# A change to a kernel

A Trainium2 kernel in raw Bass. Each change is traced through the code before it is run; then its result is given, and at the end why.

## The inputs

From the reference program:

~~~python
D_MODEL = 1024
BATCH = 1
SEQ = 256
DEPTH = 2
HEAD_DIM = 64
DIFF_HEADS = 4
FOX_HEADS = 8
DIFF_QK_WIDTH = 2 * DIFF_HEADS * HEAD_DIM
DIFF_V_WIDTH = DIFF_HEADS * 2 * HEAD_DIM
FOX_WIDTH = FOX_HEADS * HEAD_DIM
ROT_DIM = HEAD_DIM // 4
ROPE_THETA = 500000.0
Q_BLOCK = 128
N_GROUPS = 4
EXPERTS_PER_GROUP = 8
EXPERT_FF = 512
TOP_K_INNER = 2
EPS = 1e-6
SPLIT_SIZES = (DIFF_QK_WIDTH, DIFF_QK_WIDTH, DIFF_V_WIDTH, FOX_WIDTH, FOX_WIDTH, FOX_WIDTH, FOX_HEADS, 2 * D_MODEL)
IN_COLS = sum(SPLIT_SIZES)
kernel_name = "hybrid_diffattn_fox_hmoe_block"
_drawn_inputs = setup_inputs
def setup_inputs(seed: int = 0) -> dict:
    key = jax.random.key(seed)
    ks = jax.random.split(key, 26)
    f32 = jnp.float32
    L, D, d = DEPTH, D_MODEL, HEAD_DIM
    G, E, F = N_GROUPS, EXPERTS_PER_GROUP, EXPERT_FF
    def nrm(k, shape, scale):
        return jax.random.normal(k, shape, f32) * scale
    def gain(k, shape):
        return 1.0 + 0.05 * jax.random.normal(k, shape, f32)
    return {
        "x": jax.random.normal(ks[0], (BATCH, SEQ, D), f32),
        "positions": jnp.broadcast_to(jnp.arange(SEQ, dtype=jnp.int32), (BATCH, SEQ)),
        "ln1_g": gain(ks[1], (L, D)),
        "w_in": nrm(ks[2], (L, D, IN_COLS), D ** -0.5),
        "b_forget": 2.0 + 0.5 * jax.random.normal(ks[3], (L, FOX_HEADS), f32),
        "q_norm_diff_g": gain(ks[4], (L, d)),
        "k_norm_diff_g": gain(ks[5], (L, d)),
        "lam_q1": nrm(ks[6], (L, d), 0.1),
        "lam_k1": nrm(ks[7], (L, d), 0.1),
        "lam_q2": nrm(ks[8], (L, d), 0.1),
        "lam_k2": nrm(ks[9], (L, d), 0.1),
        "subln_g": gain(ks[10], (L, 2 * d)),
        "q_norm_fox_g": gain(ks[11], (L, d)),
        "k_norm_fox_g": gain(ks[12], (L, d)),
        "w_diff_out": nrm(ks[13], (L, DIFF_V_WIDTH, D), DIFF_V_WIDTH ** -0.5),
        "w_fox_out": nrm(ks[14], (L, FOX_WIDTH, D), FOX_WIDTH ** -0.5),
        "w_o": nrm(ks[15], (L, D, D), D ** -0.5),
        "ln2_g": gain(ks[16], (L, D)),
        "w_router_group": nrm(ks[17], (L, D, G), D ** -0.5),
        "b_router_group": nrm(ks[18], (L, G), 0.01),
        "w_router_expert": nrm(ks[19], (L, D, G * E), D ** -0.5),
        "b_router_expert": nrm(ks[20], (L, G * E), 0.01),
        "w_exp_gate": nrm(ks[21], (L, G, E, D, F), D ** -0.5),
        "w_exp_up": nrm(ks[22], (L, G, E, D, F), D ** -0.5),
        "w_exp_down": nrm(ks[23], (L, G, E, F, D), F ** -0.5),
    }
def setup_inputs(seed=0):
    import zlib
    import numpy as np
    out = dict(_drawn_inputs(seed))
    spreads = {}
    factors = {'lam_q2': 2.729, 'b_router_group': 3.937, 'b_router_expert': 3.041}
    for name, (base, spread) in spreads.items():
        noise = np.random.default_rng([zlib.crc32(name.encode()), seed]).standard_normal(out[name].shape)
        drawn = base * np.exp(spread * noise) if base else spread * noise
        out[name] = __import__('jax').numpy.asarray(drawn.astype(out[name].dtype))
    for name, factor in factors.items():
        out[name] = (out[name] * factor).astype(out[name].dtype)
    return out
~~~

## The kernel

This version passes the check below. Parts that the changes do not touch are left out, as marked.

~~~python
import math
from contextlib import ExitStack
import numpy as np
import concourse.bass as bass
from concourse import mybir
ALU = mybir.AluOpType
ACT = mybir.ActivationFunctionType
F32 = mybir.dt.float32
F32R = mybir.dt.float32r
I32 = mybir.dt.int32
AX = mybir.AxisListType
P = 128
D = 1024
T = 256
TT = T // P
L = 2
HD = 64
KD = D // P
DIFF = 4
FOX = 8
MAPS = 2 * DIFF + FOX
# ... lines 22 to 26 left out
G, EG = 4, 8
E = G * EG
FF = 512
KF = FF // P
NP = E // 2
CAP = 64
SCALE = HD ** -0.5
NEG = -1.0e30
SLOTS = 6
CHUNK = 4096
FZ = 6 * 512
AUG = HD + 2
FRONT = 14
DIFF_OUT, FOX_OUT, W_O = 10, 11, 12
SLOT_OF = [(n + 2) % 3 for n in range(FRONT)]
# ... lines 42 to 49 stand in the diff
STATS = [1, 1] + 4 * [TT * 8] + [TT * DIFF] + [1, 1]
NORM1, QK0, SUBLN, NORM2 = 0, 2, 6, 7
def last_unit(s):
    if s < 0 or s >= MAPS:
        return None
    if s < 2 * DIFF:
        return s // 2 if s % 2 else None
# ... lines 57 to 64 stand in the diff
                 lam_k2, subln_g, q_norm_fox_g, k_norm_fox_g, w_diff_out, w_fox_out, w_o, ln2_g, w_router_group,
                 b_router_group, w_router_expert, b_router_expert, w_exp_gate, w_exp_up, w_exp_down, out):
    with ExitStack() as ctx:
        def sb(name, shape, dt=F32):
            return ctx.enter_context(nc.sbuf_tensor(name, shape, dt))
        def sem(name):
            return ctx.enter_context(nc.semaphore(name))
        def sb_and_split(name, shape):
            at = -(-nc.sbuf_base // 32) * 32
            return sb(name, shape), nc.alloc_sbuf_tensor_at(name + "_split", shape, F32R, offset=at)
        ring, ring_split = sb_and_split("ring", [P, SLOTS, CHUNK])
        xr = sb("xr", [P, TT, D])
# ... lines 77 to 89 stand in the diff
                      for i in range(2)]
        merged_lo, merged_hi = gT_split[:, 0:KD, :], gT_split[:, KD:2 * KD, :]
        rows = qkf[:, 0:4 * 3 * P].rearrange("p (b n) -> p b n", b=4)
        dT = qkT[:, 0:4 * 2 * T].rearrange("p (b k t) -> p b k t", b=4, k=2)
# ... lines 94 to 99 stand in the diff
        act_gate = carve(1024, FF)
        hid = carve(1536, FF)
        hidT = carve(2048, FF).rearrange("p (f s) -> p f s", f=KF)
# ... lines 103 to 106 left out
        over_hid = gT[:, 0:4, :]
        over_act = gT[:, 4:8, :]
# ... lines 109 to 114 left out
        rank_w = sb("rank_w", [P, EG])
# ... lines 116 to 145 left out
        neg_max = sb("neg_max", [P, MAPS, 2])
        row_sum = sb("row_sum", [P, MAPS, 2])
        row_inv = sb("row_inv", [P, MAPS, 2])
        lg = sb("lg", [P, TT, G + E])
        r1 = sb("r1", [P, TT, 4])
# ... lines 151 to 156 stand in the diff
        gsel = sb("gsel", [P, TT, EG, G])
        chosen = sb("chosen", [P, TT, G, EG])
        gate = sb("gate", [P, TT, E])
        gate_over = sb("gate_over", [P, TT, E])
        place = sb("place", [P, TT, E])
# ... lines 162 to 164 left out
        ps = ctx.enter_context(nc.psum_tensor("ps", [P, 8, 512], F32))
        slot_full = [sem(f"slot_full{i}") for i in range(SLOTS)]
        angles_in, rows_in, x_loaded, params_in = sem("angles_in"), sem("rows_in"), sem("x_loaded"), sem("params_in")
        late_in = sem("late_in")
        w_hi, w_lo = sem("w_hi"), sem("w_lo")
        fz_w_hi, fz_w_lo = sem("fz_w_hi"), sem("fz_w_lo")
        consts_made, gains_psum, gains_sb = sem("consts_made"), sem("gains_psum"), sem("gains_sb")
        lam_sums, lam_exp, angles_ready, sincos_ready = sem("lam_sums"), sem("lam_exp"), sem("angles_ready"), sem("sincos_ready")
        meansq_ready, rstd_ready = sem("meansq_ready"), sem("rstd_ready")
        hn_ready, hT_psum, hT_act, hT_dve = sem("hn_ready"), sem("hT_psum"), sem("hT_act"), sem("hT_dve")
        h_hi_ready, h_lo_ready = sem("h_hi_ready"), sem("h_lo_ready")
        fz_psum, fz_bent, fz_ln, logf_ready = sem("fz_psum"), sem("fz_bent"), sem("fz_ln"), sem("logf_ready")
        logfT_psum, logf_sb, cum_psum = sem("logfT_psum"), sem("logf_sb"), sem("cum_psum")
        CUM = T + TT * FOX
        tok_psum, tok_sb, qk_ready = sem("tok_psum"), sem("tok_sb"), sem("qk_ready")
        qkT_psum, dT_sb, fT_sb = sem("qkT_psum"), sem("dT_sb"), sem("fT_sb")
        s_psum, max_ready, exp_done, p_ready = sem("s_psum"), sem("max_ready"), sem("exp_done"), sem("p_ready")
        pT_psum, pT_sb, pv_psum, pv_sb = sem("pT_psum"), sem("pT_sb"), sem("pv_psum"), sem("pv_sb")
        subln_ready = sem("subln_ready")
        gz_psum, gz_sb = sem("gz_psum"), sem("gz_sb")
        headT_psum, head_hi_ready, head_lo_ready = sem("headT_psum"), sem("head_hi_ready"), sem("head_lo_ready")
        y_psum, sum_ready, merged_hi_ready, merged_lo_ready, wo_psum = (sem("y_psum"), sem("sum_ready"),
                                                                       sem("merged_hi_ready"), sem("merged_lo_ready"), sem("wo_psum"))
        logits_psum, centred, route_exp, chosen_ready, pos_psum = sem("logits_psum"), sem("centred"), sem("route_exp"), sem("chosen_ready"), sem("pos_psum")
        pick_ready, gather_psum, gather_sb = sem("pick_ready"), sem("gather_psum"), sem("gather_sb")
        gu_psum, silu_done, hid_ready = sem("gu_psum"), sem("silu_done"), sem("hid_ready")
        down_psum, down_sb = sem("down_psum"), sem("down_sb")
        hidT_psum, hidT_sb = sem("hidT_psum"), sem("hidT_sb")
        pg_ready, spread_psum, spread_sb = sem("pg_ready"), sem("spread_psum"), sem("spread_sb")
        comb_psum, comb_added = sem("comb_psum"), sem("comb_added")
        ov_loaded, ov_gu, ov_silu, ov_hid, ov_down, ov_added = (sem("ov_loaded"), sem("ov_gu"), sem("ov_silu"),
# ... lines 196 to 208 stand in the diff
            return memory[:, s, :].rearrange("p (c n) -> p c n", c=KF)
        def part_of(memory, s, q, n):
            return memory[:, s, CHUNK // QUARTERS * q:CHUNK // QUARTERS * (q + n)]
        def front_used(l, n):
# ... lines 213 to 215 left out
                return gz_psum, l * 16 + 4 * (n - 5)
            if n < W_O:
# ... lines 218 to 224 stand in the diff
        @block.sync
        def _(sp):
            cols = [0, 512, 3 * 512, 4 * 512, 2 * 512, 5 * 512] + [FZ + FOX + 512 * j for j in range(4)]
            def load(dst, src, landed):
                sp.dma_start(dst, src).then_inc(landed, 16)
            def to_all(a):
                flat = a.rearrange("l n -> (l n)").unsqueeze(0)
                return flat.broadcast_to([P, flat.shape[1]]).rearrange("p (l n) -> p l n", l=L)
# ... lines 233 to 255 left out
            def front(l, first):
                for n in range(FRONT):
                    held = [m for m in range(n) if SLOT_OF[m] == SLOT_OF[n]]
                    if held:
                        sp.wait_ge(*front_used(l, held[-1]))
                    elif not first:
                        sp.wait_ge(*pair_used(l * NP - 1, PAIR_SLOT.index(SLOT_OF[n])))
                    dst = by_k(SLOT_OF[n])
                    if n < 10:
                        src = of_layer(w_in, l)[:, :, cols[n]:cols[n] + 512].rearrange("a (c p) n -> p (a c) n", p=P)
                    elif n < W_O:
                        dst = by_f(SLOT_OF[n])
                        src = of_layer([w_diff_out, w_fox_out][n - 10], l).rearrange("a (c p) n -> p (a c) n", p=P)
                    else:
                        h = 512 * (n - W_O)
                        src = of_layer(w_o, l)[:, :, h:h + 512].rearrange("a (c p) n -> p (a c) n", p=P)
                    sp.dma_start(dst, src).then_inc(slot_full[SLOT_OF[n]], 16)
                    if first and n == 0:
                        later_params()
                    if first and n == 2:
# ... lines 276 to 290 stand in the diff
                most = sp.value_load(flags[0:1, 0:1], min_val=0, max_val=T)
                before = sp.value_load(flags[0:1, 1:2], min_val=0, max_val=L)
                with sp.If(most > CAP):
                    def load_expert(e):
                        for i in range(3):
                            w = [w_exp_gate, w_exp_up, w_exp_down][i]
                            src = w[bass.ds(l * E + e, 1)].rearrange("a (c p) n -> p (a c) n", p=P)
                            sp.dma_start(by_k(i) if i < 2 else by_f(i), src).then_inc(ov_loaded, 16)
                    sp.wait_ge(down_psum, l * (2 * NP) + 2 * NP)
                    load_expert(0)
                    with sp.Fori(1, E) as e:
                        sp.wait_ge(ov_down, before * (4 * E) + 4 * e)
                        load_expert(e)
                    sp.wait_ge(ov_down, before * (4 * E) + 4 * E)
                    sp.sem_inc(ov_passed, 1)
# ... lines 306 to 311 left out
            sp.wait_ge(x_final, 1)
            sp.dma_start(out.rearrange("b (t p) d -> p (b t) d", p=P), xr[:, :, :]).then_inc(out_stored, 16)
            sp.wait_ge(out_stored, 16)
# ... lines 315 to 347 left out
        def _(act):
# ... lines 349 to 355 left out
            with act.Fori(0, L) as l:
                def split_hi(n, q, quarters):
                    if q == 0:
                        act.wait_ge(*front_full(l, n))
                        before = [m for m in range(n) if HI_SLOT[m] == HI_SLOT[n]]
                        if before:
                            act.wait_ge(*front_used(l, before[-1]))
                        elif n == W_O:
                            act.wait_ge(*front_used(l, 9))
                    act.activation(part_of(ring_split, HI_SLOT[n], q, quarters), part_of(ring, SLOT_OF[n], q, quarters),
                                   ACT.Copy).then_inc(w_hi, quarters)
# ... lines 367 to 379 left out
                split_hi(1, 2, 2)
                for j in range(6):
                    for t in range(TT):
                        act.wait_ge(tok_psum, l * 12 + 2 * j + t + 1)
                        src = ps[:, t, :]
                        if j < 2:
                            dst = qk_diff[:, j, t, :]
                        elif j < 4:
                            dst, src = qk_fox[:, j - 2, t, :, 0:HD], src.rearrange("p (m d) -> p m d", m=8)
# ... lines 389 to 397 stand in the diff
                        act.activation(fz_e[:, :], fz_e[:, :], ACT.Ln, bias=1.0).then_inc(fz_ln, 1)
                for m in range(FOX):
                    act.wait_ge(qkT_psum, l * 12 + 4 + m + 1)
                    act.activation(fT[0:AUG, m, :, :].rearrange("p k t -> p (k t)"), ps[0:AUG, 4 + m % 4, :],
                                   ACT.Copy).then_inc(fT_sb, 1)
                for s in range(MAPS + 2):
                    if s < MAPS:
                        buf = rows[:, s % 4, :]
                        act.wait_ge(max_ready, l * MAPS + s + 1)
# ... lines 407 to 411 left out
                        act.activation(gT[:, s, :], ps[:, s % 2, 0:T], ACT.Tanh, scale=0.5).then_inc(gz_sb, 1)
                    if s == MAPS:
# ... lines 414 to 418 left out
                    if u is not None:
                        act.wait_ge(pT_psum, l * UNITS + u + 1)
                        if u >= 2:
# ... lines 422 to 430 stand in the diff
                    act.activation(head_hi[:, 2 * b:2 * b + 2, :].rearrange("p c t -> p (c t)"), ps[:, 4 + b, :],
                                   ACT.Copy).then_inc(head_hi_ready, 1)
                split_hi(W_O, 2, 2)
                for b in range(4):
                    act.wait_ge(sum_ready, l * 4 + b + 1)
                    act.activation(merged_hi[:, 2 * b:2 * b + 2, :], gT[:, 2 * b:2 * b + 2, :],
                                   ACT.Copy).then_inc(merged_hi_ready, 1)
                    if b >= 2:
                        split_hi(W_O + 1, 2 * (b - 2), 2)
# ... lines 440 to 445 left out
                act.wait_ge(centred, l + 1)
# ... lines 447 to 453 stand in the diff
                    for h in range(2):
                        act.wait_ge(down_psum, 2 * r + (h + 1))
                        act.activation(down[:, 512 * h:512 * (h + 1)], ps[:, 4 + h, :], ACT.Copy).then_inc(down_sb, 1)
                with act.Fori(0, NP) as p:
                    pair(l * NP + p)
                most = act.value_load(flags[0:1, 0:1], min_val=0, max_val=T)
                before = act.value_load(flags[0:1, 1:2], min_val=0, max_val=L)
                with act.If(most > CAP):
                    with act.Fori(0, E) as e:
                        for f in range(KF):
                            act.wait_ge(ov_gu, before * (4 * E) + 4 * e + (f + 1))
                            act.activation(over_act[:, f, :], ps[:, f, 0:T], ACT.Silu).then_inc(ov_silu, 1)
        @block.vector
        def _(dve):
# ... lines 468 to 485 left out
            parts, rest = [], 2 * math.pi
# ... lines 487 to 503 left out
            dve.tensor_reduce(lam_s[:, :, :], lam_p[:, :, :, :], AX.X, ALU.add).then_inc(lam_sums, 1)
# ... lines 505 to 516 left out
            with dve.Fori(0, L) as l:
# ... lines 518 to 524 left out
                def split_lo(n, q, quarters):
                    dve.wait_ge(w_hi, l * SPLITS + (QUARTERS * n + q + quarters))
                    dve.tensor_tensor(part_of(ring_split, SLOT_OF[n], q, quarters), part_of(ring, SLOT_OF[n], q, quarters),
                                      part_of(ring_split, HI_SLOT[n], q, quarters).bitcast(F32),
                                      ALU.subtract).then_inc(w_lo, quarters)
# ... lines 530 to 534 left out
                for b in range(4):
                    dve.wait_ge(h_hi_ready, l * 4 + b + 1)
                    for c in (2 * b, 2 * b + 1):
                        last = dve.scalar_tensor_tensor(out=h_lo[:, c, :], in0=ps[:, b, (c % 2) * T:(c % 2 + 1) * T],
                                                        scalar=gains[:, bass.ds(l * KD + c, 1)],
                                                        in1=h_hi[:, c, :].bitcast(F32), op0=ALU.mult, op1=ALU.subtract)
                    last.then_inc(h_lo_ready, 1)
                    if b == 0:
                        split_lo(0, 0, 2)
                split_lo(0, 2, 2)
                dve.wait_ge(fz_w_hi, l + 1)
                dve.tensor_tensor(w_fz_lo[:, :, :], w_fz[:, bass.ds(l, 1), :, :].rearrange("p a c n -> p (a c) n"),
# ... lines 547 to 553 stand in the diff
                    dve.tensor_scalar(fz_n[:, :], fz_z[:, :], -1.0, None, ALU.mult)
# ... lines 555 to 561 stand in the diff
                    dve.wait_ge(tok_sb, l * 12 + 2 * j + 2)
                    if j == 0:
# ... lines 564 to 566 left out
                    else:
                        heads = [qk_fox[:, j - 2, t, :, 0:HD] for t in range(TT)]
# ... lines 569 to 574 left out
                    dve.tensor_reduce(meansq[:, k, :], squares.rearrange("p (m d) -> p m d", d=HD), AX.X,
                                      ALU.add).then_inc(meansq_ready, 1)
# ... lines 577 to 584 left out
                    for t in range(TT):
                        last = dve.tensor_tensor(heads[t], heads[t], gain, ALU.mult)
                    if j < 2:
# ... lines 588 to 596 left out
                        for t in range(TT):
                            a, b = heads[t][:, :, 0:HALF], heads[t][:, :, HALF:ROT]
                            dve.tensor_tensor(a, rot[:, 0, t], rot[:, 1, t], ALU.subtract)
                            last = dve.tensor_tensor(b, rot[:, 2, t], rot[:, 3, t], ALU.add)
                    elif j == 3:
                        dve.wait_ge(cum_psum, l + 1)
                        for t in range(TT):
                            cum = ps[:, 7, CUM + FOX * t:CUM + FOX * (t + 1)]
                            dve.tensor_scalar(qk_fox[:, 0, t, :, HD], cum, 1.0 / SCALE, None, ALU.mult)
                            dve.memset(qk_fox[:, 0, t, :, HD + 1], 1.0)
                            dve.memset(qk_fox[:, 1, t, :, HD], 1.0)
# ... lines 608 to 614 stand in the diff
                                        ps[:, 7, T:T + TT * FOX]).then_inc(logf_sb, 1)
                split_lo(6, 0, 2)
                split_lo(6, 2, 2)
# ... lines 618 to 625 stand in the diff
                    if b < 2:
                        dve.scalar_tensor_tensor(out=lo, in0=ps[:, b, :], scalar=sub_gain_now[:, :],
                                                 in1=hi.bitcast(F32), op0=ALU.mult,
                                                 op1=ALU.subtract).then_inc(head_lo_ready, 1)
                    else:
                        dve.tensor_tensor(lo, ps[:, 4 + b, :], hi.bitcast(F32),
                                          ALU.subtract).then_inc(head_lo_ready, 1)
                for s in range(MAPS + 2):
                    if s < MAPS:
                        buf = rows[:, s % 4, :]
                        dve.wait_ge(s_psum, l * MAPS + s + 1)
# ... lines 637 to 646 left out
                    if u is not None:
                        dve.wait_ge(exp_done, l * MAPS + s)
                        if u < DIFF:
# ... lines 650 to 658 left out
                            for q, (a, b) in enumerate(((0, P), (P, 3 * P))):
                                last = dve.scalar_tensor_tensor(
# ... lines 661 to 678 left out
                    if s == 10:
# ... lines 680 to 684 left out
                        dve.tensor_reduce(meansq[:, SUBLN, 0:TT * DIFF],
                                          sub_squares.rearrange("p t (h d) -> p (t h) d", h=DIFF), AX.X,
                                          ALU.add).then_inc(meansq_ready, 1)
                    if s == 12:
                        dve.wait_ge(rstd_ready, l * len(STATS) + SUBLN + 1)
                        for t in range(TT):
                            o = hn[:, t, 0:512].rearrange("p (h d) -> p h d", h=DIFF)
                            sc = rstd[:, SUBLN, DIFF * t:DIFF * (t + 1)].unsqueeze(2).broadcast_to([P, DIFF, 2 * HD])
# ... lines 693 to 699 stand in the diff
                def gated(branch, b):
                    g = gT[:, KD * branch + 2 * b:KD * branch + 2 * b + 2, :].rearrange("p c t -> p (c t)")
                    dve.wait_ge(y_psum, l * KD + (4 * branch + b + 1))
                    dve.scalar_tensor_tensor(out=g, in0=g, scalar=1.0, in1=ps[:, 4 + b if branch else DIFF_BANK[b], :],
                                             op0=ALU.add, op1=ALU.mult)
                def merged_low(b):
                    dve.wait_ge(merged_hi_ready, l * 4 + b + 1)
# ... lines 707 to 714 stand in the diff
                head_low(2)
                head_low(3)
                gated(0, 3)
                split_lo(W_O, 2, 2)
                for b in range(4):
                    gated(1, b)
                    done()
                    dve.tensor_tensor(gT[:, 2 * b:2 * b + 2, :], gT[:, 2 * b:2 * b + 2, :],
                                      gT[:, KD + 2 * b:KD + 2 * b + 2, :], ALU.add).then_inc(sum_ready, 1)
# ... lines 724 to 750 left out
                for t in range(TT):
                    dve.tensor_tensor(lg[:, t, :], ps[:, 4 + t, 0:G + E],
                                      br[:, bass.ds(l, 1), :].rearrange("p a n -> p (a n)"), ALU.add)
                done()
# ... lines 755 to 764 stand in the diff
                    dve.tensor_tensor(onehot, rk[:, :, 0:n], bc(r1[:, :, 3:4], n), ALU.is_equal)
                    done()
                dve.tensor_reduce(r1[:, :, 0:1], lg[:, :, 0:G], AX.X, ALU.max)
                done()
                dve.tensor_tensor(pg[:, :, :], lg[:, :, 0:G], bc(r1[:, :, 0:1], G), ALU.subtract)
                first_of(ohg[:, :, :], lg[:, :, 0:G], r1[:, :, 0:1], G)
                for t in range(TT):
# ... lines 772 to 794 stand in the diff
                done()
                first_of(oh2[:, :, :], gsel[:, :, :, 0], r1[:, :, 2:3], EG)
                dve.tensor_tensor(oh1[:, :, :], oh1[:, :, :], oh2[:, :, :], ALU.add)
                done()
                for t in range(TT):
# ... lines 800 to 805 stand in the diff
                done()
                dve.reciprocal(r1[:, :, 2:3], r1[:, :, 2:3])
                done()
                dve.tensor_tensor(pe_[:, :, :], pe_[:, :, :], bc(r1[:, :, 2:3], EG), ALU.mult)
                done()
                dve.tensor_tensor(pe_[:, :, :], pe_[:, :, :], bc(r1[:, :, 0:1], EG), ALU.mult)
# ... lines 812 to 836 left out
                def make_pick_gate(p):
                    for t in range(TT):
                        for e in range(2):
                            last = dve.tensor_scalar(pick_gate[:, t, CAP * e:CAP * (e + 1)], slot_no[:, :],
                                                     place[:, t, bass.ds(2 * p + e, 1)],
                                                     gate[:, t, bass.ds(2 * p + e, 1)], ALU.is_equal, ALU.mult)
                    last.then_inc(pg_ready, 1)
                def gathered(r):
                    g2 = gains[:, bass.ds(l * KD + L * KD, KD)].unsqueeze(2).broadcast_to([P, KD, P])
                    for h in range(2):
                        dve.wait_ge(gather_psum, 2 * r + (h + 1))
                        cs = slice(4 * h, 4 * h + 4)
                        dve.tensor_tensor(xg[:, cs, :], ps[:, h, :].rearrange("p (c s) -> p c s", c=4), g2[:, cs, :],
# ... lines 850 to 856 stand in the diff
                    dve.tensor_copy(spread, ps[:, 3, 0:T]).then_inc(spread_sb, 1)
                def add_pair(r):
                    for g in range(4):
# ... lines 860 to 862 left out
                        dve.tensor_tensor(xh, xh, ps[:, 6 + h, :], ALU.add).then_inc(comb_added, 1)
                def pair(p, first, last):
# ... lines 865 to 873 stand in the diff
                        gathered(r + 1)
                make_pick(0)
                make_pick_gate(0)
                gathered(l * NP)
                pair(0, True, False)
                with dve.Fori(1, NP - 1) as p:
                    pair(p, False, False)
                pair(NP - 1, False, True)
                add_pair(l * NP + NP - 1)
                most = dve.value_load(flags[0:1, 0:1], min_val=0, max_val=T)
                before = dve.value_load(flags[0:1, 1:2], min_val=0, max_val=L)
                with dve.If(most > CAP):
                    with dve.Fori(0, E) as e:
                        for f in range(KF):
                            dve.wait_ge(ov_silu, before * (4 * E) + 4 * e + (f + 1))
                            dve.tensor_tensor(over_hid[:, f, :], over_act[:, f, :], ps[:, f, T:2 * T],
                                              ALU.mult).then_inc(ov_hid, 1)
                        for g in range(4):
                            t, h = g // 2, g % 2
                            dve.wait_ge(ov_down, before * (4 * E) + 4 * e + (g + 1))
                            xh = xr[:, t, 512 * h:512 * (h + 1)]
                            dve.scalar_tensor_tensor(out=xh, in0=ps[:, 4 + g, :],
                                                     scalar=gate_over[:, t, bass.ds(e, 1)], in1=xh, op0=ALU.mult,
                                                     op1=ALU.add).then_inc(ov_added, 1)
# ... lines 898 to 900 left out
        def _(pe):
            mm = nc.tensor.matmul
# ... lines 903 to 919 left out
            with pe.Fori(0, L) as l:
# ... lines 921 to 931 left out
                def split_done(n, quarters):
                    pe.wait_ge(w_lo, l * SPLITS + (QUARTERS * n + quarters))
# ... lines 934 to 990 left out
                def branch(i, b):
                    heads = [(head_hi[:, 4 * i + c, :], head_lo[:, 4 * i + c, :]) for c in range(KF)]
                    bank = 4 + b if i else DIFF_BANK[b]
# ... lines 994 to 997 left out
                for s in range(MAPS + 2):
                    if s < MAPS:
                        if s < 2 * DIFF:
                            m = s // 2 + DIFF * (s % 2)
                            half = slice(HD * (m % 2), HD * (m % 2 + 1))
# ... lines 1003 to 1005 left out
                        if s >= 2:
                            pe.wait_ge(max_ready, l * MAPS + s - 1)
# ... lines 1008 to 1027 left out
                    if u is not None:
# ... lines 1029 to 1032 left out
                        else:
                            pe.wait_ge(exp_done, l * MAPS + s)
# ... lines 1035 to 1039 left out
                    if u is not None:
# ... lines 1041 to 1046 left out
                        group(ps[:, 6 + u % 2, dv:2 * dv], [(b[:, P:2 * P], val[:, 0, v0:v0 + dv]),
                                                           (b[:, 2 * P:3 * P], val[:, 1, v0:v0 + dv])]).then_inc(pv_psum, 1)
# ... lines 1049 to 1095 left out
                group(ps[:, 6, 0:E], [(tri_strict[:, :], ch[0])])
                group(ps[:, 6, E:2 * E], [(ones[:, :], ch[0]), (tri_strict[:, :], ch[1])])
                group(ps[:, 6, 2 * E:3 * E], [(ones[:, :], ch[0]), (ones[:, :], ch[1])]).then_inc(pos_psum, 1)
                def gather(r):
                    pe.wait_ge(pick_ready, r + 1)
                    for c in range(KD):
                        last = group(ps[:, c // 4, P * (c % 4):P * (c % 4 + 1)],
                                     [(hn[:, t, P * c:P * (c + 1)], pick[:, t, :]) for t in range(TT)])
# ... lines 1104 to 1127 stand in the diff
                    last_t.then_inc(hidT_psum, 1)
                    pe.wait_ge(pg_ready, r + 1)
                    for t in range(TT):
                        last_t = nc.tensor.transpose(ps[:, 3, P * t:P * (t + 1)], pick_gate[:, t, :], ident[:, :])
                    last_t.then_inc(spread_psum, 1)
# ... lines 1133 to 1147 stand in the diff
                        t, h = g // 2, g % 2
                        if g >= 2:
                            pe.wait_ge(comb_added, 4 * r + (g - 1))
# ... lines 1151 to 1160 stand in the diff
                    def over(e, first):
                        n = before * (4 * E) + 4 * e
                        pe.wait_ge(ov_loaded, before * (48 * E) + 48 * e + 48)
                        for f in range(KF):
                            for i in range(2):
                                last = group(ps[:, f, T * i:T * (i + 1)],
                                             [(by_k(i)[:, c, P * f:P * (f + 1)], hT[:, c, :]) for c in range(KD)])
                            last.then_inc(ov_gu, 1)
                        pe.wait_ge(ov_hid, n + 4)
                        if first:
                            pe.wait_ge(comb_added, l * (4 * NP) + 4 * NP)
# ... lines 1172 to 1202 left out
~~~

## The check

Each version is built for the chip and then run in the instruction-level simulator with its race detector on. The run must end, and the outputs must be finite and agree with the reference within bounds. A version can fail by a data race, a semaphore race, a deadlock, NaN or inf, wrong values, a read of memory that it has not written, or a refusal by the build. The simulator fills memory that was never written with NaN and refuses most reads of bytes that still belong to an earlier tile.

## Change 1, to the kernel above

~~~diff
--- before.py
+++ after.py
@@ -42,8 +42,9 @@
 HI_SLOT = [4 + n % 2 for n in range(W_O)] + [3, 4]
 HT_SLOT = 3
 PAIR_SLOT = [1, 5, 2, 3, 0, 4]
+EXTRA = 2
 FRONT_FILLS = [SLOT_OF.count(s) for s in range(SLOTS)]
-LAYER_FILLS = [n + NP for n in FRONT_FILLS]
+LAYER_FILLS = [FRONT_FILLS[s] + NP - (s in PAIR_SLOT[:EXTRA]) for s in range(SLOTS)]
 QUARTERS = 4
 SPLITS = FRONT * QUARTERS
 DIFF_BANK = [2, 3, 0, 1]
@@ -57,8 +58,13 @@
     return DIFF + s - 2 * DIFF
 def map_of_unit(u):
     return 2 * u + 1 if u < DIFF else 2 * DIFF + u - DIFF
-HI_STEP = {4 * (n - 7) - 1 + q: (n, q) for n in range(8, W_O) for q in range(QUARTERS)}
-LO_STEP = {s + 1: part for s, part in HI_STEP.items()}
+HI_STEP = {0: (7, 0, 2), 1: (7, 2, 2)}
+LO_STEP = {}
+for _n in range(8, W_O):
+    _a = 4 * (_n - 7)
+    HI_STEP.update({_a - 1: (_n, 0, 2), _a: (_n, 2, 1), _a + 1: (_n, 3, 1)})
+    LO_STEP.update({_a: (_n, 0, 1), _a + 1: (_n, 1, 2), _a + 2: (_n, 3, 1)})
+LO_STEP.update({1: (7, 0, 2), 2: (7, 2, 2)})
 def lam_init(l):
     return 0.8 - 0.6 * math.exp(-0.3 * l)
 def hybrid_trunk(nc, x, positions, ln1_g, w_in, b_forget, q_norm_diff_g, k_norm_diff_g, lam_q1, lam_k1, lam_q2,
@@ -77,13 +83,14 @@
         hn = sb("hn", [P, TT, D])
         hT = sb("hT", [P, KD, T])
         qkd, qkd_split = sb_and_split("qkd", [P, 2 * TT * 8 * HD])
-        qkf, qkf_split = sb_and_split("qkf", [P, 2 * TT * 8 * AUG])
+        vq, vq_split = sb_and_split("vq", [P, TT * 2 * 512 + 2 * TT * 8 * AUG])
+        qkf, qkf_split = vq[:, TT * 1024:TT * 1024 + 2 * TT * 8 * AUG], vq_split[:, TT * 1024:TT * 1024 + 2 * TT * 8 * AUG]
+        val = vq[:, 0:TT * 1024].rearrange("p (t n) -> p t n", t=TT)
         qkT = sb("qkT", [P, (4 + 8) * 2 * T])
-        val = sb("val", [P, TT, 2 * 512])
         gT, gT_split = sb_and_split("gT", [P, 2 * KD, T])
         pT = sb("pT", [P, 2, 3 * P])
         qk_diff = qkd[:, :].rearrange("p (k t n) -> p k t n", k=2, t=TT)
-        qk_fox = qkf[:, :].rearrange("p (k t m a) -> p k t m a", k=2, t=TT, m=8)
+        qk_fox = qkf.rearrange("p (k t m a) -> p k t m a", k=2, t=TT, m=8)
         head_lo = qkd_split[:, :].rearrange("p (c t) -> p c t", c=8)
         head_hi = qkf_split[:, 0:8 * T].rearrange("p (c t) -> p c t", c=8)
         h_hi, h_lo = [ring_split[:, HT_SLOT, KD * T * i:KD * T * (i + 1)].rearrange("p (c t) -> p c t", c=KD)
@@ -94,6 +101,7 @@
         fT = qkT[:, 4 * 2 * T:12 * 2 * T].rearrange("p (m k t) -> p m k t", m=8, k=2)
         squares = gT[:, 0:4, :].rearrange("p a b -> p (a b)")
         sub_squares = qkd[:, 0:TT * 512].rearrange("p (t n) -> p t n", t=TT)
+        extra = [vq[:, 0:CHUNK], gT[:, :, :].rearrange("p c t -> p (c t)")]
         def carve(at, n):
             return qkT[:, at:at + n]
         xg = carve(0, 1024).rearrange("p (c s) -> p c s", c=KD)
@@ -151,6 +159,7 @@
         pg = sb("pg", [P, TT, G])
         ohg = sb("ohg", [P, TT, G])
         pe_ = sb("pe_", [P, TT, EG])
+        lg_e = sb("lg_e", [P, TT, EG])
         oh1 = sb("oh1", [P, TT, EG])
         oh2 = sb("oh2", [P, TT, EG])
         rk = sb("rk", [P, TT, EG])
@@ -196,13 +205,17 @@
                                                                sem("ov_hid"), sem("ov_down"), sem("ov_added"))
         ANGLES, ROWS, PARAMS, LATE = TT + 4, 3, 2 * L + 4, 4
         ov_passed = sem("ov_passed")
+        extra_full = [sem(f"extra_full{i}") for i in range(EXTRA)]
         x_final, out_stored = sem("x_final"), sem("out_stored")
         def front_full(l, n):
             s = SLOT_OF[n]
             return slot_full[s], (l * LAYER_FILLS[s] + SLOT_OF[:n + 1].count(s)) * 16
         def pair_full(l, p, i):
+            if i < EXTRA and isinstance(p, int) and p == 1:
+                return extra_full[i], (l + 1) * 16
             s = PAIR_SLOT[i]
-            return slot_full[s], (l * LAYER_FILLS[s] + p + (FRONT_FILLS[s] + 1)) * 16
+            passed = 0 if i >= EXTRA or (isinstance(p, int) and p == 0) else 1
+            return slot_full[s], (l * LAYER_FILLS[s] + p + (FRONT_FILLS[s] + 1 - passed)) * 16
         def by_k(s, memory=ring):
             return memory[:, s, :].rearrange("p (c n) -> p c n", c=KD)
         def by_f(s, memory=ring):
@@ -218,7 +231,7 @@
                 return y_psum, l * KD + 4 * (n - 9)
             return wo_psum, l * 4 + (n - W_O + 3)
         def pair_used(r, i):
-            return (gu_psum, 2 * r + (i // 2 + 1)) if i < 4 else (down_psum, 2 * r + 2)
+            return (gu_psum, 4 * r + (i + 1)) if i < 4 else (down_psum, 2 * r + (i - 3))
         def of_layer(w, l):
             return w[bass.ds(l, 1)]
         block = ctx.enter_context(nc.Block())
@@ -276,15 +289,28 @@
                         router_params()
             def experts(l):
                 def pair_chunk(p, i):
-                    s = PAIR_SLOT[i]
-                    w = [w_exp_gate, w_exp_up, w_exp_down][i // 2]
-                    src = w[bass.ds(l * E + 2 * p + i % 2, 1)].rearrange("a (c p) n -> p (a c) n", p=P)
-                    sp.dma_start(by_k(s) if i < 4 else by_f(s), src).then_inc(slot_full[s], 16)
+                    w = [w_exp_gate, w_exp_up, w_exp_down][i // 2][bass.ds(l * E + 2 * p, 2)]
+                    if i < 4:
+                        src = w.rearrange("a (c k p) n -> p k (a c) n", k=2, p=P)[:, i % 2]
+                    else:
+                        src = w[:, :, 512 * (i % 2):512 * (i % 2 + 1)].rearrange("a (c p) n -> p (a c) n", p=P)
+                    first_extra = isinstance(p, int) and p == 1 and i < EXTRA
+                    dst = extra[i] if first_extra else ring[:, PAIR_SLOT[i], :]
+                    sp.dma_start(dst.rearrange("p (c n) -> p c n", c=8), src).then_inc(
+                        extra_full[i] if first_extra else slot_full[PAIR_SLOT[i]], 16)
                 for i in range(6):
                     held = [m for m in range(FRONT) if PAIR_SLOT[i] in (SLOT_OF[m], HI_SLOT[m])]
                     sp.wait_ge(*front_used(l, held[-1]))
                     pair_chunk(0, i)
-                with sp.Fori(1, NP) as p:
+                for i in range(EXTRA):
+                    pair_chunk(1, i)
+                for i in range(EXTRA, 6):
+                    sp.wait_ge(*pair_used(l * NP, i))
+                    pair_chunk(1, i)
+                for i in range(6):
+                    sp.wait_ge(*pair_used(l * NP + (0 if i < EXTRA else 1), i))
+                    pair_chunk(2, i)
+                with sp.Fori(3, NP) as p:
                     for i in range(6):
                         sp.wait_ge(*pair_used(l * NP + p - 1, i))
                         pair_chunk(p, i)
@@ -389,9 +415,10 @@
                         else:
                             dst = val[:, t, 512 * (j - 4):512 * (j - 3)]
                         act.activation(dst, src, ACT.Copy).then_inc(tok_sb, 1)
-                    split_hi(j + 2, 0, 2)
-                    split_hi(j + 2, 2, 2)
-                    if j == 0:
+                    if j < 5:
+                        split_hi(j + 2, 0, 2)
+                        split_hi(j + 2, 2, 2)
+                    if j == 1:
                         act.wait_ge(fz_bent, l + 1)
                         act.activation(fz_e[:, :], fz_n[:, :], ACT.Exp)
                         act.drain()
@@ -422,9 +449,7 @@
                             act.wait_ge(pv_psum, l * UNITS + u - 1)
                         act.activation(pT[:, u % 2, :], ps[:, 4 + u % 2, 0:3 * P], ACT.Copy).then_inc(pT_sb, 1)
                     if s in HI_STEP:
-                        split_hi(*HI_STEP[s], 1)
-                for s in range(MAPS + 2, max(HI_STEP) + 1):
-                    split_hi(*HI_STEP[s], 1)
+                        split_hi(*HI_STEP[s])
                 split_hi(W_O, 0, 2)
                 for b in range(2, 4):
                     act.wait_ge(headT_psum, l * 4 + b + 1)
@@ -447,7 +472,7 @@
                 act.activation(pg[:, :, :], pg[:, :, :], ACT.Exp)
                 act.activation(pe_[:, :, :], pe_[:, :, :], ACT.Exp).then_inc(route_exp, 1)
                 def pair(r):
-                    act.wait_ge(gu_psum, 2 * r + 1)
+                    act.wait_ge(gu_psum, 4 * r + 2)
                     act.activation(act_gate, ps[:, 2, :], ACT.Silu).then_inc(silu_done, 1)
                     act.wait_ge(hidT_psum, r + 1)
                     act.activation(hidT.rearrange("p f s -> p (f s)"), ps[:, 2, :], ACT.Copy).then_inc(hidT_sb, 1)
@@ -547,7 +572,7 @@
                                   w_fz_hi[:, :, :].bitcast(F32), ALU.subtract).then_inc(fz_w_lo, 1)
                 split_lo(1, 0, 2)
                 split_lo(1, 2, 2)
-                def forget():
+                def forget_bent():
                     dve.wait_ge(fz_psum, l + 1)
                     dve.tensor_scalar(fz_z[:, :], ps[0:FOX, 7, 0:T], bf[:, bass.ds(l, 1)], None, ALU.add)
                     done()
@@ -555,7 +580,7 @@
                     done()
                     dve.tensor_tensor(fz_n[:, :], fz_n[:, :], fz_z[:, :], ALU.min).then_inc(fz_bent, 1)
                     dve.tensor_scalar(fz_z[:, :], fz_z[:, :], 0.0, None, ALU.min)
-                    done()
+                def forget_log():
                     dve.wait_ge(fz_ln, l + 1)
                     dve.tensor_tensor(fz_n[:, :], fz_z[:, :], fz_e[:, :], ALU.subtract).then_inc(logf_ready, 1)
                 for j in range(4):
@@ -608,7 +633,9 @@
                             last = dve.tensor_scalar(qk_fox[:, 1, t, :, HD + 1], cum, -1.0 / SCALE, None, ALU.mult)
                     last.then_inc(qk_ready, 1)
                     if j == 0:
-                        forget()
+                        forget_bent()
+                    if j == 1:
+                        forget_log()
                     if j == 2:
                         dve.wait_ge(logfT_psum, l + 1)
                         dve.tensor_copy(log_f[:, :, :].rearrange("p t m -> p (t m)"),
@@ -618,8 +645,6 @@
                 for b in range(4):
                     dve.wait_ge(qkT_psum, l * 12 + b + 1)
                     dve.tensor_copy(dT[:, b, :, :].rearrange("p k t -> p (k t)"), ps[:, 2 + b, :]).then_inc(dT_sb, 1)
-                split_lo(7, 0, 2)
-                split_lo(7, 2, 2)
                 def head_low(b):
                     dve.wait_ge(head_hi_ready, l * 4 + b + 1)
                     hi, lo = [a[:, 2 * b:2 * b + 2, :].rearrange("p c t -> p (c t)") for a in (head_hi, head_lo)]
@@ -693,7 +718,7 @@
                             last = dve.tensor_tensor(o, o, sc, ALU.mult)
                         last.then_inc(subln_ready, 1)
                     if s in LO_STEP:
-                        split_lo(*LO_STEP[s], 1)
+                        split_lo(*LO_STEP[s])
                     if s == MAPS:
                         for b in range(2):
                             head_low(b)
@@ -707,8 +732,6 @@
                     dve.tensor_tensor(merged_lo[:, 2 * b:2 * b + 2, :], gT[:, 2 * b:2 * b + 2, :],
                                       merged_hi[:, 2 * b:2 * b + 2, :].bitcast(F32),
                                       ALU.subtract).then_inc(merged_lo_ready, 1)
-                for s in range(MAPS + 2, max(LO_STEP) + 1):
-                    split_lo(*LO_STEP[s], 1)
                 for b in range(3):
                     gated(0, b)
                 split_lo(W_O, 0, 2)
@@ -755,10 +778,9 @@
                 def bc(a, n):
                     return a.broadcast_to([P, TT, n])
                 def first_of(onehot, score, best, n):
-                    dve.tensor_tensor(onehot, score, bc(best, n), ALU.is_equal)
-                    done()
-                    dve.tensor_tensor(rk[:, :, 0:n], onehot, rank_w[:, 0:n].unsqueeze(1).broadcast_to([P, TT, n]),
-                                      ALU.mult)
+                    for t in range(TT):
+                        dve.scalar_tensor_tensor(out=rk[:, t, 0:n], in0=score[:, t], scalar=best[:, t, :],
+                                                 in1=rank_w[:, 0:n], op0=ALU.is_equal, op1=ALU.mult)
                     done()
                     dve.tensor_reduce(r1[:, :, 3:4], rk[:, :, 0:n], AX.X, ALU.max)
                     done()
@@ -772,23 +794,13 @@
                     dve.tensor_tensor(gsel[:, t], lg[:, t, G:G + E].rearrange("p (g e) -> p e g", g=G),
                                       ohg[:, t:t + 1, :].broadcast_to([P, EG, G]), ALU.mult)
                 done()
-                dve.tensor_reduce(pe_[:, :, :], gsel[:, :, :, :], AX.X, ALU.add)
-                done()
-                dve.tensor_reduce(r1[:, :, 1:2], pe_[:, :, :], AX.X, ALU.max)
-                done()
-                dve.tensor_tensor(pe_[:, :, :], pe_[:, :, :], bc(r1[:, :, 1:2], EG), ALU.subtract).then_inc(centred, 1)
-                dve.wait_ge(route_exp, l + 1)
-                dve.tensor_reduce(r1[:, :, 0:1], pg[:, :, :], AX.X, ALU.add)
-                dve.tensor_reduce(r1[:, :, 1:2], pe_[:, :, :], AX.X, ALU.add)
-                done()
-                dve.reciprocal(r1[:, :, 0:2], r1[:, :, 0:2])
-                done()
-                dve.tensor_tensor(pe_[:, :, :], pe_[:, :, :], bc(r1[:, :, 1:2], EG), ALU.mult)
-                done()
-                dve.tensor_reduce(r1[:, :, 2:3], pe_[:, :, :], AX.X, ALU.max)
-                done()
-                first_of(oh1[:, :, :], pe_[:, :, :], r1[:, :, 2:3], EG)
-                dve.scalar_tensor_tensor(out=gsel[:, :, :, 0], in0=oh1[:, :, :], scalar=-2.0, in1=pe_[:, :, :],
+                dve.tensor_reduce(lg_e[:, :, :], gsel[:, :, :, :], AX.X, ALU.add)
+                done()
+                dve.tensor_reduce(r1[:, :, 1:2], lg_e[:, :, :], AX.X, ALU.max)
+                done()
+                dve.tensor_tensor(pe_[:, :, :], lg_e[:, :, :], bc(r1[:, :, 1:2], EG), ALU.subtract).then_inc(centred, 1)
+                first_of(oh1[:, :, :], lg_e[:, :, :], r1[:, :, 1:2], EG)
+                dve.scalar_tensor_tensor(out=gsel[:, :, :, 0], in0=oh1[:, :, :], scalar=NEG, in1=lg_e[:, :, :],
                                          op0=ALU.mult, op1=ALU.add)
                 done()
                 dve.tensor_reduce(r1[:, :, 2:3], gsel[:, :, :, 0], AX.X, ALU.max)
@@ -800,6 +812,14 @@
                     last = dve.tensor_tensor(chosen[:, t], ohg[:, t, :].unsqueeze(2).broadcast_to([P, G, EG]),
                                              oh1[:, t:t + 1, :].broadcast_to([P, G, EG]), ALU.mult)
                 last.then_inc(chosen_ready, 1)
+                dve.wait_ge(route_exp, l + 1)
+                dve.tensor_reduce(r1[:, :, 0:1], pg[:, :, :], AX.X, ALU.add)
+                dve.tensor_reduce(r1[:, :, 1:2], pe_[:, :, :], AX.X, ALU.add)
+                done()
+                dve.reciprocal(r1[:, :, 0:2], r1[:, :, 0:2])
+                done()
+                dve.tensor_tensor(pe_[:, :, :], pe_[:, :, :], bc(r1[:, :, 1:2], EG), ALU.mult)
+                done()
                 dve.tensor_tensor(pe_[:, :, :], pe_[:, :, :], oh1[:, :, :], ALU.mult)
                 done()
                 dve.tensor_reduce(r1[:, :, 2:3], pe_[:, :, :], AX.X, ALU.add)
@@ -850,7 +870,7 @@
                                           ALU.mult).then_inc(gather_sb, 1)
                 def hidden(r):
                     dve.wait_ge(silu_done, r + 1)
-                    dve.wait_ge(gu_psum, 2 * r + 2)
+                    dve.wait_ge(gu_psum, 4 * r + 4)
                     dve.tensor_tensor(hid, act_gate, ps[:, 3, :], ALU.mult).then_inc(hid_ready, 1)
                 def spread_out(r):
                     dve.wait_ge(spread_psum, r + 1)
@@ -865,9 +885,9 @@
                     r = l * NP + p
                     if not last:
                         make_pick(p + 1)
-                    hidden(r)
                     if not first:
                         add_pair(r - 1)
+                    hidden(r)
                     spread_out(r)
                     if not last:
                         make_pick_gate(p + 1)
@@ -1104,24 +1124,30 @@
                         if c % 4 == 3:
                             last.then_inc(gather_psum, 1)
                 def both(bank, parts):
-                    for i, (a, bs) in enumerate(parts):
+                    for i, (a, b) in enumerate(parts):
                         for e in range(2):
                             half = slice(CAP * e, CAP * (e + 1))
-                            last = mm(ps[half, bank, :], a[:, half], bs[e], start=(i == 0), stop=(i == len(parts) - 1))
-                    return last
+                            last = mm(ps[half, bank, :], a[:, half], b[e], start=(i == 0), stop=(i == len(parts) - 1))
+                        yield i, last
                 def pair(p, first, last):
                     r = l * NP + p
                     if first:
                         gather(r)
                     pe.wait_ge(gather_sb, 2 * r + 2)
+                    def weights(i):
+                        w = extra[i] if i < EXTRA and isinstance(p, int) and p == 1 else ring[:, PAIR_SLOT[i], :]
+                        w = w.rearrange("p (a c n) -> p a c n", a=2, c=4)
+                        return [[w[:, e, c, :] for e in range(2)] for c in range(4)]
                     for i in range(2):
                         pe.wait_ge(*pair_full(l, p, 2 * i))
-                        pe.wait_ge(*pair_full(l, p, 2 * i + 1))
-                        ws = [by_k(PAIR_SLOT[2 * i + e]) for e in range(2)]
-                        both(2 + i, [(xg[:, c, :], [w[:, c, :] for w in ws]) for c in range(KD)]
-                             ).then_inc(gu_psum, 1)
-                    if not first:
-                        combine(r - 1)
+                        ws = weights(2 * i) + weights(2 * i + 1)
+                        for c, done_c in both(2 + i, [(xg[:, 2 * (c % 4) + c // 4, :], ws[c]) for c in range(KD)]):
+                            if c == 3:
+                                done_c.then_inc(gu_psum, 1)
+                                pe.wait_ge(*pair_full(l, p, 2 * i + 1))
+                        done_c.then_inc(gu_psum, 1)
+                        if i == 0 and not first:
+                            combine(r - 1, p)
                     pe.wait_ge(hid_ready, r + 1)
                     for f in range(KF):
                         last_t = nc.tensor.transpose(ps[:, 2, P * f:P * (f + 1)], hid[:, P * f:P * (f + 1)], ident[:, :])
@@ -1133,15 +1159,14 @@
                     if not last:
                         gather(r + 1)
                     pe.wait_ge(hidT_sb, r + 1)
-                    pe.wait_ge(*pair_full(l, p, 4))
-                    pe.wait_ge(*pair_full(l, p, 5))
                     for h in range(2):
-                        cols = slice(512 * h, 512 * (h + 1))
-                        both(4 + h, [(hidT[:, f, :], [by_f(PAIR_SLOT[4 + e])[:, f, cols] for e in range(2)]) for f in range(KF)]
-                             ).then_inc(down_psum, 1)
-                    if not first:
+                        pe.wait_ge(*pair_full(l, p, 4 + h))
+                        for f, done_f in both(4 + h, [(hidT[:, f, :], weights(4 + h)[f]) for f in range(KF)]):
+                            pass
+                        done_f.then_inc(down_psum, 1)
+                def combine(r, after):
+                    if not (isinstance(after, int) and after == 1):
                         pe.wait_ge(comb_added, 4 * r)
-                def combine(r):
                     pe.wait_ge(down_sb, 2 * r + 2)
                     pe.wait_ge(spread_sb, r + 1)
                     for g in range(4):
@@ -1151,10 +1176,11 @@
                         group(ps[:, 6 + h, :], [(spread[:, P * t:P * (t + 1)], down[:, 512 * h:512 * (h + 1)])]
                               ).then_inc(comb_psum, 1)
                 pair(0, True, False)
-                with pe.Fori(1, NP - 1) as p:
+                pair(1, False, False)
+                with pe.Fori(2, NP - 1) as p:
                     pair(p, False, False)
                 pair(NP - 1, False, True)
-                combine(l * NP + NP - 1)
+                combine(l * NP + NP - 1, NP)
                 most = pe.value_load(flags[0:1, 0:1], min_val=0, max_val=T)
                 before = pe.value_load(flags[0:1, 1:2], min_val=0, max_val=L)
                 with pe.If(most > CAP):
~~~

### Trace

1. The hunks, in order.
 - Constants: `EXTRA = 2`; `LAYER_FILLS` loses one fill on slots 1 and 5.
 - `HI_STEP`/`LO_STEP` become tables of (n, q, quarters) and now include n=7.
 - `val` and `qkf` become parts of `vq`; `extra` views `vq[:, 0:4096]` and all of `gT`; `lg_e` is new.
 - `extra_full`, `pair_full` and `pair_used` get new counts. The SP expert loads change in source layout and in loop.
 - ACT: no split at j=5 in the token loop; forget moves to j==1; the map loop calls `split_hi(*HI_STEP[s])`; the tail loop is removed; the `gu_psum` wait changes.
 - DVE: forget is split in two; `split_lo(7, ...)` moves into the map loop; `split_lo(*LO_STEP[s])`; the tail loop is removed; routing is reordered; `add_pair` goes ahead of `hidden`.
 - PE: `both` becomes a generator, chunks hold half of K for two experts, and `combine` moves between gate and up.

2. Fill counts. `SLOT_OF` is 2,0,1,2,... over 14 entries, so `FRONT_FILLS` is [5,4,5,0,0,0] and `LAYER_FILLS` is [21,19,21,16,16,15]. Slot 1 is filled for p=0 (fill 5), skipped for p=1, then filled for p=2. `pair_full` gives p=0: 4+0+1=5; p=2: 2+4+1-1=6; p=15: 15+4=19. All agree, and slot 5 gives 1, 2, 15. `extra_full` is `(l + 1) * 16`, with one load each per layer. Closed.

3. Do the extra buffers overwrite live data? `vq` has 2048 + 2112 = 4160 columns and 4096 are used. The loads into `extra` follow six `front_used` waits. The last of these, slot 0 and slot 4 with held[-1]=13, is `wo_psum` at l*4+4. By then PE has finished with `val`, `rows`, `head_hi` and the merged halves in `gT`, because matmuls complete in program order. A use of `gT` by the second norm would lie in lines left out, so that point stays open.

4. Chunk layout. Source row is `(c*2+k)*128+p` with k=i%2; merging (a c) needs stride(a)=524288=4*131072, which holds. PE pairs `weights(2i)+weights(2i+1)` index c with `xg[:, 2 * (c % 4) + c // 4, :]`, that is 2c'+k. Correct. Down: c is f, columns are half h, and the a-stride 512*1024=4*(128*1024) also merges. Correct.

5. `gu_psum` counts. Each pair increments at c==3 and c==7 for gate and up, which makes four. `pair_used` returns 4r+i+1 for i<4; ACT waits 4r+2 (bank 2 complete); DVE waits 4r+4 (bank 3 complete). Down: i=4 gives 2r+1, i=5 gives 2r+2. All match.

6. Can `combine(r-1)` between gate and up lock with DVE? It waits `down_sb` 2(r-1)+2 and `spread_sb` r, both produced in pair r-1. For g>=2 it waits `comb_added`, which comes from `add_pair(r - 1)`. DVE issues that before `hidden(r)`, which itself needs 4r+4. There is no cycle. The start wait `comb_added` 4(r-1) covers banks 6 and 7; only the first combine of a layer skips it, and `pick_ready` has already ordered the DVE reads of bank 6. `down` and `spread` for r are rewritten only after `down_psum` and `spread_psum`, which PE issues after that combine. Closed.

7. Routing. ACT's in-place Exp on `pe_` starts at `centred`; `first_of` now reads `lg_e`, so it does not touch `pe_`. Masking by `NEG` leaves the second-best logit. The sums wait for `route_exp`. In `first_of`, `scalar=best[:, t, :]` is a [P,1] operand, a form the VectorE accepts. Closed.

8. Forget. `forget_log` at j=1 waits `fz_ln`, which ACT makes at its j==1 after `fz_bent` from DVE's j=0. The order is consistent. The removed `done()` leaves the min on `fz_z` followed by the whole of DVE's j=1 work before `fz_z` is read, and that work holds explicit `done()` drains, which order the two.

9. The split tables, by hand. n runs over 8..11, so `_a` is 4, 8, 12, 16.
 - `HI_STEP` keys: 0, 1; 3,4,5; 7,8,9; 11,12,13; 15,16,17.
 - `LO_STEP` keys: 1, 2; 4,5,6; 8,9,10; 12,13,14; 16,17,18.
 The loop is `for s in range(MAPS + 2)` with MAPS = 16, hence s = 0..17. Every HI key is reached. Is LO key 18, `(11, 3, 1)`, reached? The only call is `if s in LO_STEP: split_lo(*LO_STEP[s])` inside that loop. The loop that ran `range(MAPS + 2, max(LO_STEP) + 1)` is removed. After it come `gated(0, b)` for three b and `split_lo(W_O, 0, 2)`, with nothing for n=11. Quarter 3 of `FOX_OUT` is therefore never split low, in either layer.

10. What follows in layer 0? `split_lo` increments `w_lo` by `quarters`. After n=10 the count is 44; after n=11 it is 47, where 48 is due. `split_lo(W_O, 0, 2)` waits `w_hi` 50, which ACT reaches because HI is complete, and lifts `w_lo` to 49. A PE wait for 48 would then pass, and the fox output matmul would read slot 1's last quarter as the full weight instead of its low part. That is wrong data but no stop. DVE wrote nothing there that remains unordered, so no race comes from it.

11. The count goes on: `split_lo(W_O, 2, 2)` gives 51, and four quarters of n=13 give 55. `SPLITS` is 56, and `split_done(n, quarters)` waits `l * SPLITS + (QUARTERS * n + quarters)`. For the whole of n=13 that is 4*13+4 = 56. The call sites are in left-out lines, but the second half of `w_o` cannot be multiplied safely without its last quarter, and the counter convention gives 56 for it. Could layer 1 supply the missing one? DVE reaches layer 1 only after `logits_psum` and the expert pairs, which need `wo_psum` from PE. PE stands at 56, DVE waits on PE, ACT waits on `hT_psum`, and SP waits on `wo_psum`. Nothing advances.

12. Ranking. The missing increment stops every schedule in layer 0. The wrong low quarter of step 10 comes earlier but would show only in outputs, and the run never gets that far. The open point of step 3 is only a possibility and comes from unprinted lines. The forecast is a hang on `w_lo`.

Verdict before the run: it deadlocks (chance of passing: 3 in 100).

### Result

The version read memory that it had not written, or went out of bounds.

~~~text
RuntimeError: Attempt to read data for sbuf tensor ring_split_49 (id: 7) accessed memory that's potentially conflicting with
  - ring (line 75, 
~~~

## Trying a fix

Steps 9 and 10 found it: `LO_STEP[18]` is never run. In the cut message, `ring_split_49` (id 7) is the reader's view; line 75 allocates `ring`, whose loaded bytes are likely the unsplit quarter of slot 1. The repair must supply that split before `split_lo(W_O, 0, 2)`.

~~~diff
--- before.py
+++ after.py
@@ -733,4 +733,6 @@
                                       merged_hi[:, 2 * b:2 * b + 2, :].bitcast(F32),
                                       ALU.subtract).then_inc(merged_lo_ready, 1)
+                for s in range(MAPS + 2, max(LO_STEP) + 1):
+                    split_lo(*LO_STEP[s])
                 for b in range(3):
                     gated(0, b)
~~~

The restored loop runs once, at 18. It waits for `w_hi` 48, which ACT reaches at its step 17, writes the last quarter and brings `w_lo` to 48, so the later counts end at 56. No buffer or new ordering cycle is added. The remaining risk is a fault that the early stop hid, chiefly the reuse of `gT` and `vq` as `extra` beside left-out lines, or the new expert counts. Chance of passing: 86 in 100.

The patched version passed the check.

The pass confirms that the missing step 18 was the fault and that no other stopped this check; the patched version was not run on a chip. The patch cures it by producing the missing low part. It takes back only the removal of the DVE tail loop, so one quarter is split after the map loop; the other hunks stay, none tested alone. The printed code shows no other table key out of reach.

## Why change 1 failed

The rule comes from the message and the check's description: the simulator refuses most reads through one name of bytes last written through its alias, and it refused this one. Before the change, the tail loop ran every `LO_STEP` key past the last loop index, so each quarter was written under `ring_split` before its use. A chip would be harmed (not run): the fox output product would take the unsplit fp32 weights of that quarter where the small residual belongs, so they would count about twice if the left-out PE lines add a high and a low product. If those lines also wait for 56, PE would then stall as step 11 says.

The trace in hindsight. Step 9 found the unreachable key and step 10 traced the 47, the 49 and the premature pass of 48. Step 10 then went wrong: "That is wrong data but no stop." It treated the read as ordinary finite data, without asking under which name the quarter was last written. `sb_and_split` allocates `ring_split` at the offset of `ring`. The fill goes to `ring`, and the low part is written under the other name by `split_lo`. That was enough to ask who had written that quarter as `ring_split` between the fill of chunk 11 and the read, and the answer was nobody: the low parts of the earlier chunks in slot 1 were overwritten by that fill.

Step 12 wrongly ranked the later stall first because "the run never gets that far" to the outputs. A refused read stops the run at the read, most likely before PE could reach chunk 13, whose place rests on left-out lines. The stall at 56 in step 11 is arithmetic from the same missing increment and was not seen in a run. The patched version does not have that shortfall, since its count reaches 56 in layer 0.

To carry over. When a tail loop is removed, compare the largest key of every step table with the last loop index. Where a skipped step was the only writer under an aliased name since the last fill under the other name, expect the refused read at the first use, ahead of any later shortfall in the shared counter.
